# A change to a kernel

A Trainium2 kernel in Tile for eight cores. Each change is traced through the code before it is run; then its result is given, and at the end why.

## The inputs

From the reference program:

~~~python
D_MODEL = 2048
BATCH = 1
SEQ = 256
DEPTH = 1
GRID_W = 64
CTX_LEN = 256
RWKV_HEADS = 16
RWKV_HEAD_DIM = 64
RWKV_WIDTH = RWKV_HEADS * RWKV_HEAD_DIM
DECAY_LORA = 96
ICL_LORA = 96
GATE_LORA = 64
RWKV_GN_EPS = 64e-5
GLA_HEADS = 4
GLA_KEY_DIM = 128
GLA_VAL_DIM = 256
GLA_QK_WIDTH = GLA_HEADS * GLA_KEY_DIM
GLA_V_WIDTH = GLA_HEADS * GLA_VAL_DIM
GLA_GATE_LORA = 16
GLA_TAU = 16.0
GLA_CHUNK = 64
GLA_NORM_EPS = 1e-5
D_FF_RAW = -(-8 * D_MODEL // 3)
D_FF = -(-D_FF_RAW // 256) * 256
NORM_EPS = 1e-6
RWKV_SPLITS = (RWKV_WIDTH, RWKV_WIDTH, RWKV_WIDTH, DECAY_LORA, DECAY_LORA, ICL_LORA, ICL_LORA, GATE_LORA)
GLA_SPLITS = (GLA_QK_WIDTH, GLA_QK_WIDTH, GLA_V_WIDTH, GLA_V_WIDTH, GLA_GATE_LORA, GLA_GATE_LORA)
RWKV_IN = sum(RWKV_SPLITS)
MIX_IN = RWKV_IN + sum(GLA_SPLITS)
N_IN = MIX_IN + 2 * D_MODEL
kernel_name = 'hybrid_rwkv7_gla_gated_dit_block'
~~~

The reference program's inputs, by name, type and shape, before any split over the cores:

~~~text
x: bfloat16 [1, 256, 2048]
c: bfloat16 [1, 2048]
ctx: bfloat16 [1, 256, 2048]
c_ctx: bfloat16 [2048]
ada_w: bfloat16 [1, 2048, 12288]
ada_b: bfloat16 [1, 12288]
norm_pre_mix: bfloat16 [1, 2048]
norm_post_mix: bfloat16 [1, 2048]
norm_pre_ffn: bfloat16 [1, 2048]
norm_post_ffn: bfloat16 [1, 2048]
w_in: bfloat16 [1, 2048, 10720]
shift_mu: bfloat16 [1, 3520]
rwkv_w0: bfloat16 [1, 2, 1024]
rwkv_w2: bfloat16 [1, 2, 96, 1024]
rwkv_a0: bfloat16 [1, 2, 1024]
rwkv_a2: bfloat16 [1, 2, 96, 1024]
rwkv_g2: bfloat16 [1, 64, 1024]
rwkv_k_k: bfloat16 [1, 1024]
rwkv_k_a: bfloat16 [1, 1024]
rwkv_r_k: bfloat16 [1, 16, 64]
rwkv_ln_g: bfloat16 [1, 1024]
rwkv_ln_b: bfloat16 [1, 1024]
w_rwkv_up: bfloat16 [1, 1024, 2048]
gla_alpha_up: bfloat16 [1, 2, 16, 512]
gla_alpha_b: bfloat16 [1, 2, 512]
gla_norm_g: bfloat16 [1, 1024]
w_gla_up: bfloat16 [1, 1024, 2048]
w_out: bfloat16 [1, 2048, 2048]
ffn_w_gate: bfloat16 [1, 2048, 5632]
ffn_w_up: bfloat16 [1, 2048, 5632]
ffn_w_down: bfloat16 [1, 5632, 2048]
~~~

## The kernel

This version passes the check below. Parts that the changes do not touch are left out, as marked.

~~~python
import ml_dtypes
import numpy as np
import concourse.bass as bass
from concourse import mybir
GROUPS = [list(range(8))]
AF = mybir.ActivationFunctionType
OP = mybir.AluOpType
BF = mybir.dt.bfloat16
F32 = mybir.dt.float32
EXP_HALF = float(np.exp(-0.5))
def input_shard_spec():
    e = ("core_a", "core_b", "hbm")
    h = ("core_a", "core_b")
    return {
        "rwkv_w0": (None, None, e), "rwkv_a0": (None, None, e),
        "rwkv_w2": (None, None, None, e), "rwkv_a2": (None, None, None, e),
        "rwkv_g2": (None, None, e),
        "rwkv_k_k": (None, e), "rwkv_k_a": (None, e), "rwkv_ln_g": (None, e), "rwkv_ln_b": (None, e),
        "rwkv_r_k": (None, e, None),
        "w_rwkv_up": (None, None, e), "w_gla_up": (None, None, e), "w_out": (None, e, None),
        "ffn_w_gate": (None, None, e), "ffn_w_up": (None, None, e), "ffn_w_down": (None, e, None),
        "gla_alpha_up": (None, None, None, h), "gla_alpha_b": (None, None, h), "gla_norm_g": (None, e),
# ... lines 23 to 57 left out
def kernel(tc, ins, outs):
    nc = tc.nc
    V, S, T, Q = nc.vector, nc.scalar, nc.tensor, nc.gpsimd
    ds = bass.ds
    ins = {k: v[:] for k, v in ins.items()}
# ... lines 63 to 72 left out
    with tc.sbuf_pool(name="wpool", bufs=1) as wp, tc.sbuf_pool(name="tmp", bufs=1) as tp, \
# ... lines 74 to 78 left out
        def sb(shape, dt, name):
            size = int(np.prod(shape[1:])) * (2 if dt == BF else 4)
            if size <= 256:
                return tp.tile(shape, dt, name=name)
            cls = 512
            while cls < size:
                cls *= 2
            for odd in (544, 1056):
                if odd - 32 < size <= odd:
                    cls = odd
            if size > 512 * 10 and cls - size > 2048:
                cls = size
            q = pool_free.setdefault(cls, [])
            if q:
                tag = q.pop(0)
            else:
                pool_n[cls] = pool_n.get(cls, 0) + 1
                tag = f"c{cls}_{pool_n[cls]}"
            t_ = tp.tile(shape, dt, name=name, tag=tag)
            tile_tag[id(t_)] = (cls, tag, t_)
            return t_
        def free(*tiles):
            for t_ in tiles:
                cls, tag, _ = tile_tag.pop(id(t_))
                pool_free[cls].append(tag)
        def wt(shape, name):
            return wp.tile(shape, BF, name=name, tag="w", bufs=11)
        def acc(name):
            return pp.tile([128, 512], F32, name=name, tag="acc", bufs=2)
        def sm(name, dt=F32, n=512):
            return pp.tile([128, n], dt, name=name, tag="sm", bufs=6)
        alln = [0]
        def anyps(name):
            alln[0] += 1
            return acc(name) if alln[0] % 4 == 0 else sm(name)
        SYNC = mybir.DependencyInfo(mybir.DependencyClass.Sync, mybir.DependencyReason.DATA)
        def gate(ins_, after):
            if after is not None:
                tc.add_manual_dep(ins_.ins, after.ins.name, SYNC, reason="gate")
        load_gate = [None]
        def ld_(out, in_):
            r = nc.sync.dma_start(out=out, in_=in_)
            gate(r, load_gate[0])
            return r
        def mm(out, lhsT, rhs, start=True, stop=True):
            return T.matmul(out, lhsT, rhs, start=start, stop=stop)
        def tt(out, a, b, op, eng=None):
            (eng or V).tensor_tensor(out, a, b, op=op)
        def ts(out, a, s1, s2, o0, o1, eng=None):
            (eng or V).tensor_scalar(out, a, s1, s2, op0=o0, op1=o1)
        def ts1(out, a, s1, o0, eng=None):
            (eng or V).tensor_scalar(out, a, s1, None, op0=o0)
        def stt(out, a, s, b, o0, o1):
            V.scalar_tensor_tensor(out, a, s, b, op0=o0, op1=o1)
        def act(out, a, f, scale=1.0, bias=0.0, **kw):
            S.activation(out, a, f, bias=bias, scale=scale, **kw)
        def bc(ap, n):
            return ap.unsqueeze(2).broadcast_to([ap.shape[0], ap.shape[1], n])
        class Exchanges:
            def __init__(self, dsts, n):
                self.cm = tc.collective(replica_groups=GROUPS, shared_outs=dsts, sems=n)
                self.cc = self.cm.__enter__()
                self.n = 0
            def send(self, dst, src, **kw):
                rs = self.cc.sems[self.n]
                self.n += 1
                inc = self.cc.remote_dma_broadcast_einops(dst, src, remote_sem=rs, **kw)
                self.cc.wait_inc(rs, inc, acquire=[dst])
            def close(self):
                self.cm.__exit__(None, None, None)
# ... lines 149 to 162 left out
        def C(name, rows=slice(0, 128)):
            a, b = coff[name]
            return cst[rows, a:b]
        rows = {}
        nrow = {}
        def prm_rows(tile_, name, n, src, eng=None, cols=slice(0, 128)):
            key = id(tile_)
            a = nrow.get(key, 0)
            nrow[key] = a + n
            rows[name] = (tile_, a)
            if eng == "sp":
                ld_(tile_[a:a + n, cols], src)
            else:
                (eng or nc.gpsimd).dma_start(out=tile_[a:a + n, cols], in_=src)
# ... lines 177 to 192 left out
        L = sb([128, 8, 512], BF, "L")
# ... lines 194 to 232 left out
        def pc(name, j=0, n=1):
            tile_, a = rows[name]
            return (prmA if tile_ is prA else prmB if tile_ is prB else prmC)[:, a + j:a + j + n]
        def ada_cols(ws, name, lo, hi, ps=None):
            n = len(ws)
            for k in range(lo, hi):
                for s_, w in enumerate(ws):
                    for t in range(2):
                        o = (s_ * 2 + t) * 2
                        T.matmul(ps[:, o:o + 2], w[:, k, t * 128:(t + 1) * 128], cT[:, k, :],
                                 start=(k == 0 and o == 0), stop=(k == 15 and o == n * 4 - 2))
# ... lines 244 to 275 left out
        def dcols(n):
            a = dn[0]
            dn[0] += n
            return dcol[:, a:a + n]
# ... lines 280 to 308 left out
        def sq_act(k, a, b, c):
            act(sqj[:, a:b], xt[k // 2][:, k % 2, a:b], AF.Square, accum_out=ssx[:, k, c:c + 1])
        def sq_dve(k, a, b, c):
            xh = xt[k // 2][:, k % 2, a:b]
            V.scalar_tensor_tensor(sqv[:, 0:b - a], xh, 1.0, xh, op0=OP.mult, op1=OP.mult, accum_out=ssx[:, k, c:c + 1])
        def rs_(k):
            ts(rsx[:, k:k + 1], ssx[:, k, 0:1], ssx[:, k, 1:2], 1.0 / 2048, OP.add, OP.mult)
            Q.tensor_scalar(rsx[:, k:k + 1], rsx[:, k:k + 1], 1e-6, None, op0=OP.add)
            tt(rsx[:, k:k + 1], rsx[:, k:k + 1], mhalf[:, 0:1], OP.pow, Q)
        def scale_(k):
            ts1(xt[k // 2][:, k % 2, :], xt[k // 2][:, k % 2, :], rsx[:, k:k + 1], OP.mult)
        hTs = [wt([128, 8, 512], "hTa"), wt([128, 8, 512], "hTb")]
        def hTk(k, a, b):
            return hTs[k // 8][:, k % 8, a:b]
        tps = {}
        def trans(j, kg):
            ps = sm(f"xtp{j}{kg}", BF, 1024)
            for kq in range(4):
                k = 4 * kg + kq
                for t in range(2):
                    T.transpose(ps[:, kq * 256 + t * 128:kq * 256 + (t + 1) * 128], xt[j][:, t, k * 128:(k + 1) * 128], ident)
            tps[j, kg] = ps
        def evac(j, k, eng):
            o, i_ = hTk(k, j * 256, (j + 1) * 256), tps[j, k // 4][:, (k % 4) * 256:(k % 4 + 1) * 256]
            if eng == "V":
                ts(o, i_, s1[:, j, k:k + 1], b1[:, j, k:k + 1], OP.mult, OP.add)
            else:
                act(o, i_, AF.Identity, scale=s1[:, j, k:k + 1], bias=b1[:, j, k:k + 1])
# ... lines 337 to 383 left out
        def proj_k(ps, w, ks, lo=0, n=512):
            for k in ks:
                T.matmul(ps[:, 0:n], w[:, k, :], hTk(k, lo, lo + n), start=(k == 0), stop=(k == 15))
# ... lines 387 to 447 left out
        HP = (slice(0, 64), slice(64, 128))
        def mask(d, j):
            a = coff["masks"][0] + (d * 8 + j) * 64
            return cst[:, a:a + 64]
        def mask_b(d, j, n):
            return mask(d, j).unsqueeze(1).broadcast_to([128, n, 64])
        def c64(ap):
            return ap.rearrange("p (c t) -> p c t", t=64)
        def permuted(ap):
            return ap.rearrange("p (c r) -> p r c", r=4)
        def nat(ap):
            return ap.rearrange("p (r c) -> p r c", r=4)
        def col_rsqrt(ps_ap, n, name, mul, add, maxv=None):
            c_ = sb([128, n], F32, name + "c")
            if maxv is None:
                ts(c_[:], ps_ap, mul, add, OP.mult, OP.add)
            else:
                ts1(c_[:], ps_ap, maxv, OP.max)
            o = sb([128, n], F32, name + "r")
            tt(o[:], c_[:], mhalf[:, 0:n], OP.pow, Q)
            return o
        def shift_a(ps, name, col, segs):
            S.copy(pads[name][:, :, 1:257], ps[:, 0:segs * 256].rearrange("p (s t) -> p s t", t=256))
        def shift_b(cen, name, col, segs):
            pd = pads[name]
            sm_ = sb([128, segs, 256], BF, name + "sum")
            cen = sb([128, segs, 256], BF, name + "cen")
            tt(sm_[:], pd[:, :, 0:256], pd[:, :, 2:258], OP.add)
            ts1(cen[:], pd[:, :, 1:257], omu[:, col:col + 1], OP.mult)
            ts1(sm_[:], sm_[:], hmu[:, col:col + 1], OP.mult)
            out = sb([128, segs * 256], BF, name + "mix")
            tt(out[:].rearrange("p (s t) -> p s t", t=256), sm_[:], cen[:], OP.add)
            free(pd, cen, sm_)
            return out
        def tok64_mm(src, name):
            ps = sm(name + "ps")
            for c in range(8):
                for h in HP:
                    mm(ps[h, c * 64:(c + 1) * 64], src[h, c * 64:(c + 1) * 64], ident[h, h])
            return ps
        def tok64(src, name):
            ps = tok64_mm(src, name)
            o = sb([128, 512], BF, name)
            S.copy(o[:], ps[:])
            return o
        def blockmm(out, lhs, rhs, chunks, start=True, stop=True, oo=0, ro=0):
            for c in chunks:
                for h in HP:
                    mm(out[h, (c - oo) * 64:(c - oo + 1) * 64], lhs[h, c * 64:(c + 1) * 64],
                       rhs[h, (c - ro) * 64:(c - ro + 1) * 64], start=start, stop=stop)
# ... lines 498 to 500 left out
        proj_k(kps, wA[:, 1], range(16))
        kcen = shift_a(kps, "k", 1, 2)
        km = shift_b(kcen, "k", 1, 2)
        ptp4 = sm("ptp4", BF, 1024)
        T.transpose(ptp4[:, 0:64], prC[:], ident[0:64, 0:64])
# ... lines 506 to 508 left out
        act(sqk[:], km[:], AF.Square, scale=pc("k_k"))
        vps = acc("p_v")
        proj_k(vps, wB[:, 0], range(8))
        ps = sm("kss")
        for t in range(4):
            mm(ps[:, 2 * t:2 * t + 2], sqk[:, t * 128:(t + 1) * 128], C("headind"))
        rn = col_rsqrt(ps[:, 0:8], 8, "rn", None, None, 1e-24)
        proj_k(vps, wB[:, 0], range(8, 10))
        free(lo)
        dirs = [dict(), dict()]
        def tw_(d):
            tw = sb([48, 2, 512], BF, f"d{d}tw")
            act(tw[:], L[0:48, 2 * d:2 * d + 2, :], AF.Tanh)
            dirs[d]["tw"] = tw
        def zw(d):
            ps = sm(f"d{d}zw")
            for s_ in range(2):
                mm(ps[:], w2t[:, d, s_, :], dirs[d]["tw"][:, s_, :], start=(s_ == 0), stop=(s_ == 1))
            ld = sb([128, 512], F32, f"d{d}ld")
            act(ld[:], ps[:], AF.Tanh, scale=0.5, bias=hw0[:, d:d + 1])
            dirs[d]["ld"] = ld
            free(dirs[d]["tw"])
        def za(d):
            ps = sm(f"d{d}za")
            for s_ in range(2):
                mm(ps[:], a2t[:, d, s_, :], L[0:48, 4 + 2 * d + s_, :], start=(s_ == 0), stop=(s_ == 1))
            tha = sb([128, 512], BF, f"d{d}tha")
            act(tha[:], ps[:], AF.Tanh, scale=0.5, bias=ha0[:, d:d + 1])
            an = sb([128, 512], BF, f"d{d}an")
            ts(an[:], tha[:], -0.5, -0.5, OP.mult, OP.add, Q)
            dirs[d].update(tha=tha, an=an)
        def be0_(d):
            be0 = sb([128, 512], BF, f"d{d}be0")
            tt(be0[:], kk[:], dirs[d]["an"][:], OP.mult)
            dirs[d]["be0"] = be0
            free(dirs[d]["an"])
        def scan_(d):
            ld = dirs[d]["ld"]
            ts(ld[:], ld[:], -0.5 * EXP_HALF, -0.5 * EXP_HALF, OP.mult, OP.add)
            b = sb([128, 512], F32, f"d{d}b")
            if d == 0:
                V.tensor_tensor_scan(b[:], reset[:], ld[:], 0.0, op0=OP.mult, op1=OP.add)
            else:
                V.tensor_tensor_scan(b[:, ::-1], reset[:], ld[:, ::-1], 0.0, op0=OP.mult, op1=OP.add)
            dirs[d]["b"] = b
        def exps(d):
            D = dirs[d]
            lo_, hi_ = (1, 65) if d == 0 else (0, 64)
            Ep, b = Eps[d], D["b"]
            act(Ep[:, :, lo_:hi_], c64(b[:]), AF.Exp)
            Em = sb([128, 512], BF, f"d{d}Em")
            act(Em[:], b[:], AF.Exp, scale=-1.0)
            Wc = sb([128, 8], F32, f"d{d}Wc")
            act(Wc[:], c64(b[:])[:, :, 63 if d == 0 else 0], AF.Exp)
            free(D["ld"], b)
            D.update(Em=Em, Wc=Wc, Wprev=Ep[:, :, 0:64] if d == 0 else Ep[:, :, 1:65], Win=Ep[:, 4:8, lo_:hi_])
        def kd_(d):
            D = dirs[d]
            fk = sb([128, 512], BF, f"d{d}fk")
            ts(fk[:], D["tha"][:], hka, oka, OP.mult, OP.add)
            kd = sb([128, 512], BF, f"d{d}kd")
            tt(kd[:], km[:], fk[:], OP.mult)
            D.update(kd=kd)
            free(D["tha"], fk)
        def albe(d):
            D = dirs[d]
            al = sb([128, 512], BF, f"d{d}al")
            tt(c64(al[:]), c64(kk[:]), D["Wprev"], OP.mult)
            be = sb([128, 512], BF, f"d{d}be")
            tt(be[:], D["be0"][:], D["Em"][:], OP.mult)
            D.update(al=al, be=be)
            free(D["be0"])
        def ka_(d):
            D = dirs[d]
            ka = sb([128, 512], BF, f"d{d}ka")
            tt(ka[:], D["kd"][:], D["Em"][:], OP.mult)
            D.update(ka=ka)
            free(D["Em"])
        def rho_(d):
            D = dirs[d]
            rho = sb([128, 256], BF, f"d{d}rho")
            tt(c64(rho[:]), c64(rm[:]), D["Win"], OP.mult)
            D.update(rho=rho)
            free(Eps[d])
        def NT_mm(d):
            D = dirs[d]
            D["NTp"] = sm(f"e{d}NT")
            blockmm(D["NTp"], D["be"], D["al"], A8)
        def NT_ev(d):
            D = dirs[d]
            NT = sb([128, 512], BF, f"e{d}NTs")
            tt(c64(NT[:]), c64(D["NTp"][:]), mask_b(d, 0, 8), OP.mult)
            tt(c64(NT[:]), c64(NT[:]), C("ident2").unsqueeze(1).broadcast_to([128, 8, 64]), OP.add)
            TbT = sb([128, 512], BF, f"e{d}TbT0")
            tt(c64(TbT[:]), c64(NT[:]), mask_b(d, 2, 8), OP.mult)
            D.update(NT=NT, TbT=TbT)
        def Tb0(d):
            D = dirs[d]
            D["Tb"] = tok64(D["TbT"], f"e{d}Tb")
        def LK_(d):
            D = dirs[d]
            ps = sm(f"e{d}LK")
            blockmm(ps, D["ka"], D["al"], A8)
            LK = sb([128, 512], BF, f"e{d}LKs")
            tt(c64(LK[:]), c64(ps[:]), mask_b(d, 0, 8), OP.mult)
            D["LK"] = LK
        def M_(d):
            D = dirs[d]
            ps = sm(f"e{d}M")
            blockmm(ps, D["ka"], D["rho"], X4, oo=4, ro=4)
            for c in X4:
                for h in HP:
                    mm(ps[h, 256 + (c - 4) * 64:256 + (c - 3) * 64], D["be"][h, c * 64:(c + 1) * 64], D["rho"][h, (c - 4) * 64:(c - 3) * 64])
            M = sb([128, 512], BF, f"e{d}Ms")
            tt(c64(M[:]), c64(ps[:]), mask_b(d, 1, 8), OP.mult)
            D["M"] = M
        def tk(d, a, b):
            D = dirs[d]
            if a == "al":
                D["AZ"] = sb([128, 8, 2, 64], BF, f"e{d}AZ")
                ps = tok64_mm(D[a], f"e{d}{b}")
                S.copy(D["AZ"][:, :, 0, :], c64(ps[:]))
            else:
                D[b] = tok64(D[a], f"e{d}{b}")
            if a != "be":
                free(D[a])
        def Z_(d):
            D = dirs[d]
            ps = sm(f"e{d}Z")
            blockmm(ps, D["LK"], vtok, A8)
            S.copy(D["AZ"][:, :, 1, :], c64(ps[:]))
            free(D["LK"])
        def lev_W(d, l):
            D = dirs[d]
            ps = sm(f"i{d}{l}W")
            blockmm(ps, D["NT"], D["Tb"], A8)
            W = sb([128, 512], BF, f"i{d}{l}Ws")
            tt(c64(W[:]), c64(ps[:]), mask_b(d, 3 + l, 8), OP.mult)
            D["W"] = W
        def lev_T(d, l):
            D = dirs[d]
            W, Tb, TbT = D["W"], D["Tb"], D["TbT"]
            if l < 4:
                ps = sm(f"i{d}{l}T")
                blockmm(ps, TbT, W, A8)
                nb = sb([128, 512], BF, f"i{d}{l}nb")
                S.copy(nb[:], ps[:])
            ps = sm(f"i{d}{l}TT")
            blockmm(ps, W, TbT, A8)
            nT = sb([128, 512], BF, f"i{d}{l}nT")
            S.copy(nT[:], ps[:])
            free(W, TbT)
            if l < 4:
                free(Tb)
                D["Tb"] = nb
            D["TbT"] = nT
        def f_AU(d, hf):
            D = dirs[d]
            if hf == 0:
                D["AU"] = sb([128, 8, 2, 64], BF, f"f{d}AU")
            ps = sm(f"f{d}AU{hf}")
            for c in range(4 * hf, 4 * hf + 4):
                o = (c - 4 * hf) * 128
                for h in HP:
                    mm(ps[h, o:o + 128], D["TbT"][h, c * 64:(c + 1) * 64], D["AZ"][h, c].rearrange("p a b -> p (a b)"))
            (S.copy if hf == 0 else V.tensor_copy)(D["AU"][:, 4 * hf:4 * hf + 4].rearrange("p a b c -> p (a b c)"), ps[:])
        identrow = sb([128, 512], BF, "identrow")
        Q.tensor_copy(c64(identrow[:]), C("ident2").unsqueeze(1).broadcast_to([128, 8, 64]))
        def f_P(d):
            D = dirs[d]
            ps = sm(f"f{d}PT")
            mm(ps[:], ident, identrow[:], True, False)
            for c in A8:
                for h in HP:
                    mm(ps[h, c * 64:(c + 1) * 64], D["AU"][h, c, 0], D["bt"][h, c * 64:(c + 1) * 64], False, c == 7)
            PT = sb([128, 512], BF, f"f{d}PTs")
            S.copy(PT[:], ps[:])
            D["PT"] = PT
        def f_R(d):
            D = dirs[d]
            ps = sm(f"f{d}Rh")
            mm(ps[:, 0:256], ident, D["rho"][:], True, False)
            for c in X4:
                x_ = c - 4
                for h in HP:
                    mm(ps[h, x_ * 64:(x_ + 1) * 64], D["AU"][h, c, 0], D["M"][h, 256 + x_ * 64:256 + (x_ + 1) * 64], False, c == 7)
            Rh = sb([128, 256], BF, f"f{d}Rhs")
            V.tensor_copy(Rh[:], ps[:, 0:256])
            D["Rh"] = Rh
        G = dict()
        gdir = [dict(), dict()]
        def g_z(d):
            ps = sm(f"gz{d}")
            for s_ in range(4):
                mm(ps[:], gl_t[96:100, 4 * d + s_, :], L[96:100, 4 * d + s_, :], start=(s_ == 0), stop=(s_ == 3))
            gdir[d]["z"] = ps
        def g_sp():
            for d in range(2):
                ps = gdir[d]["z"]
                sp = sb([128, 512], F32, f"gsp{d}")
                act(sp[:, 0:256], ps[:, 0:256], AF.Softplus, scale=-1.0, bias=nab[:, d:d + 1])
                act(permuted(sp[:, 256:512]), nat(ps[:, 256:512]), AF.Softplus, scale=-1.0, bias=nab[:, d:d + 1])
                gdir[d]["sp"] = sp
        def g_scan(d):
            sp = gdir[d]["sp"]
            cx = sb([128, 257], F32, f"g{d}cx")
            cb = sb([128, 256], F32, f"g{d}cb")
            if d == 0:
                Q.memset(cx[:, 256:257], 0.0)
                V.tensor_tensor_scan(cx[:, 0:256][:, ::-1], onesb[:], sp[:, 0:256][:, ::-1], 0.0, op0=OP.mult, op1=OP.add)
                V.tensor_tensor_scan(cb[:], reset[:, 0:256], sp[:, 256:512], 0.0, op0=OP.mult, op1=OP.add)
            else:
                Q.memset(cx[:, 0:1], 0.0)
                V.tensor_tensor_scan(cx[:, 1:257], onesb[:], sp[:, 0:256], 0.0, op0=OP.mult, op1=OP.add)
                V.tensor_tensor_scan(cb[:, ::-1], reset[:, 0:256], sp[:, 256:512][:, ::-1], 0.0, op0=OP.mult, op1=OP.add)
            gdir[d].update(cx=cx, cb=cb)
        def g_rb(d):
            cb = gdir[d]["cb"]
            mid = 31 if d == 0 else 32
            rb = sb([128, 256], F32, f"g{d}rb")
            tt(c64(rb[:]), c64(cb[:]), c64(cb[:])[:, :, mid:mid + 1].broadcast_to([128, 4, 64]), OP.subtract, Q)
            gdir[d]["rb"] = rb
        def g_exp(d):
            E_ = gdir[d]
            cx, cb, rb = E_["cx"], E_["cb"], E_["rb"]
            mid, end = (31, 63) if d == 0 else (32, 0)
            cxe = cx[:, 1:257] if d == 0 else cx[:, 0:256]
            exx = sb([128, 256], BF, f"g{d}ex")
            act(exx[:], cxe, AF.Exp, scale=-1.0 / 16)
            eq = sb([128, 256], BF, f"g{d}eq")
            ek = sb([128, 256], BF, f"g{d}ek")
            act(eq[:], rb[:], AF.Exp, scale=-1.0 / 16)
            act(ek[:], rb[:], AF.Exp, scale=1.0 / 16)
            m_ = c64(cb[:])[:, :, mid]
            e_ = c64(rb[:])[:, :, end]
            fac = sb([128, 4], F32, f"g{d}fac")
            f0 = sb([128, 4], F32, f"g{d}f0")
            act(f0[:], m_, AF.Exp, scale=-1.0 / 16)
            Q.memset(fac[:], 0.0)
            if d == 0:
                tt(fac[:, 0:3], e_[:, 0:3], m_[:, 1:4], OP.add, Q)
            else:
                tt(fac[:, 1:4], e_[:, 1:4], m_[:, 0:3], OP.add, Q)
            act(fac[:], fac[:], AF.Exp, scale=-1.0 / 16)
            E_.update(exx=exx, eq=eq, ek=ek, fac=fac, f0=f0)
            free(E_["sp"], cx, cb, rb)
        def g_kx(d):
            E_ = gdir[d]
            kx = sb([128, 512], BF, f"g{d}kx")
            tt(kx[:, 0:256], G["gk"][:, 0:256], E_["exx"][:], OP.mult, Q)
            tt(kx[:, 256:512], G["gk"][:, 256:512], E_["ek"][:], OP.mult, Q)
            E_["kx"] = kx
            free(E_["exx"], E_["ek"])
        def g_qx(d):
            E_ = gdir[d]
            qx = sb([128, 256], BF, f"g{d}qx")
            tt(qx[:], G["gq"][:], E_["eq"][:], OP.mult, Q)
            E_["qx"] = qx
            free(E_["eq"])
        def g_kt(d):
            E_ = gdir[d]
            ps = sm(f"g{d}kt")
            for t in range(4):
                mm(ps[:, t * 128:(t + 1) * 128], E_["kx"][:, t * 128:(t + 1) * 128], ident)
            kt = sb([128, 4, 128], BF, f"g{d}kts")
            S.copy(kt[:], ps[:].rearrange("p (t v) -> p t v", v=128))
            E_["kt"] = kt
        def g_k(a, b):
            if a == 0:
                G["psk"] = acc("p_gk")
            proj_k(G["psk"], wC[:, 0], range(a, b))
            if b == 16:
                gk = sb([128, 512], BF, "gk")
                S.copy(gk[:, 0:256], G["psk"][:, 0:256])
                S.copy(permuted(gk[:, 256:512]), nat(G["psk"][:, 256:512]))
                G["gk"] = gk
        def g_v(a, b):
            if a == 0:
                G["psv"] = acc("p_gv")
            proj_k(G["psv"], wC[:, 1], range(a, b))
            if b == 16:
                gvm = sb([128, 512], BF, "gvm")
                S.copy(gvm[:, 0:256], G["psv"][:, 0:256])
                S.copy(permuted(gvm[:, 256:512]), nat(G["psv"][:, 256:512]))
                G["gvm"] = gvm
        def g_vt():
            ps = sm("gvt")
            for t in range(4):
                mm(ps[:, t * 128:(t + 1) * 128], G["gvm"][:, t * 128:(t + 1) * 128], ident)
            gvt = sb([128, 4, 128], BF, "gvt_s")
            S.copy(gvt[:], ps[:].rearrange("p (t v) -> p t v", v=128))
            gve = G["gve"]
            for e in range(2):
                Q.tensor_copy(gve[e][HP[e]], gvt[HP[e], 2:4, :])
            G.update(gvt=gvt)
            free(G["gvm"])
        def g_q(a, b):
            if a == 0:
                G["psq"] = acc("p_gq")
            proj_k(G["psq"], wD[:, 0], range(a, b), 256, 256)
            if b == 16:
                gq = sb([128, 256], BF, "gq")
                act(permuted(gq[:]), nat(G["psq"][:, 0:256]), AF.Copy, scale=float(128 ** -0.5))
                G["gq"] = gq
        def g_g(a, b):
            if a == 0:
                G["psg"] = acc("p_gg")
            proj_k(G["psg"], wD[:, 1], range(a, b), 256, 256)
            if b == 16:
                gth = sb([128, 256], F32, "gth")
                act(permuted(gth[:]), nat(G["psg"][:, 0:256]), AF.Tanh, scale=0.5)
                gsil = sb([128, 256], F32, "gsil")
                stt(permuted(gsil[:]), permuted(gth[:]), 1.0, nat(G["psg"][:, 0:256]), OP.add, OP.mult)
                free(gth)
                G["gsil"] = gsil
        def g_att():
            ps = sm("gatt")
            for d in range(2):
                for c in range(4):
                    o = (d * 2 + c // 2) * 64
                    mm(ps[HP[c % 2], o:o + 64], gdir[d]["kx"][:, 256 + c * 64:256 + (c + 1) * 64], gdir[d]["qx"][:, c * 64:(c + 1) * 64])
            att = G["att"]
            for d in range(2):
                for e in range(2):
                    tt(att[HP[e], d, :, e, :], ps[HP[e], d * 128:(d + 1) * 128].rearrange("p (a t) -> p a t", t=64),
                       mask(d, 1)[HP[e]].unsqueeze(1).broadcast_to([64, 2, 64]), OP.mult)
        def g_zero():
            G["att"] = sb([128, 2, 2, 2, 64], BF, "att")
            Q.memset(G["att"][:], 0.0)
            G["gve"] = [sb([128, 2, 128], BF, "gve0"), sb([128, 2, 128], BF, "gve1")]
            for e in range(2):
                Q.memset(G["gve"][e][HP[1 - e]], 0.0)
        cords = [[0, 1, 2, 3], [3, 2, 1, 0]]
        def g_S(d, i):
            D = gdir[d]
            cord = cords[d]
            ps = sm(f"gS{d}{i}")
            s_ = sb([128, 128], BF, f"gs{d}_{i}")
            if i == 0:
                for t in range(2):
                    mm(ps[:, 0:128], D["kt"][:, t, :], G["gvt"][:, t, :], t == 0, t == 1)
                ts1(s_[:], ps[:, 0:128], D["f0"][:, cord[0]:cord[0] + 1], OP.mult)
            else:
                c = cord[i - 1]
                mm(ps[:, 0:128], D["kt"][:, 2 + c // 2, :], G["gve"][c % 2][:, c // 2, :], True, False)
                mm(ps[:, 0:128], ident, D[f"s{c}"][:], False, True)
                ts1(s_[:], ps[:, 0:128], D["fac"][:, c:c + 1], OP.mult)
            D[f"s{cord[i]}"] = s_
        def g_o():
            ops = sm("o_gla")
            for pr in range(2):
                o = ops[:, pr * 128:(pr + 1) * 128]
                for d in range(2):
                    mm(o, G["gvt"][:, 2 + pr, :], G["att"][:, d, pr].rearrange("p a b -> p (a b)"), d == 0, False)
                for e in range(2):
                    c = 2 * pr + e
                    for d in range(2):
                        mm(ops[:, c * 64:(c + 1) * 64], gdir[d][f"s{c}"][:], gdir[d]["qx"][:, c * 64:(c + 1) * 64], False, d == 1 and e == 1)
            gsq = sb([128, 256], BF, "gsq")
            act(gsq[:], ops[:, 0:256], AF.Square)
            og = sb([128, 256], F32, "og")
            stt(og[:], ops[:, 0:256], pc("ng"), G["gsil"][:], OP.mult, OP.mult)
            G.update(gsq=gsq, og=og)
        def g_ss():
            ps = sm("gss")
            for t in range(2):
                mm(ps[:, t:t + 1], G["gsq"][:, t * 128:(t + 1) * 128], onesb[:, 0:1])
            gss = sb([128, 2], F32, "gss_s")
            V.tensor_copy(gss[:], ps[:, 0:2])
            exB.send(gsa[:], gss[:], repeat="R p a -> S p R a")
        def g_rs():
            gsm = sb([128, 2, 8], F32, "gsm")
            tt(gsm[:], gsa[:].rearrange("p r a -> p a r"), pmask[:].unsqueeze(1).broadcast_to([128, 2, 8]), OP.mult)
            gst = sb([128, 2], F32, "gst")
            V.reduce_sum(gst[:], gsm[:], axis=mybir.AxisListType.X)
            G["grs"] = col_rsqrt(gst[:], 2, "grs", 1.0 / 256, 1e-5)
        yb_op = [None]
        def g_y():
            grb = sb([128, 2, 128], BF, "grb")
            ts1(grb[:], bc(G["grs"][:], 128), 0.5, OP.mult)
            ps = sm("grbp")
            for t in range(2):
                mm(ps[:, t * 128:(t + 1) * 128], grb[:, t, :], ident)
            yb = sb([128, 256], BF, "yb")
            yb_op[0] = V.tensor_tensor(nat(yb[:]), permuted(G["og"][:]), permuted(ps[:, 0:256]), op=OP.mult)
            exB.send(YB[:], yb[:], repeat="R p f -> S p R f")
        gth2 = [sb([128, 2, 256], BF, f"gate{j}") for j in range(2)]
        gps = {}
        def gate_mm(j, a, b):
            if a == 0:
                gps[j] = acc(f"p_gate{j}")
            for i in range(a, b):
                t, k = i // 16, i % 16
                T.matmul(gps[j][:, t * 256:(t + 1) * 256], wG[j][:, k, t * 128:(t + 1) * 128], hTk(k, 256, 512), start=(k == 0), stop=(k == 15))
            if b == 32:
                act(gth2[j][:], gps[j][:].rearrange("p (t f) -> p t f", t=2), AF.Tanh, scale=0.5)
        m2 = sb([128, 8, 8], F32, "m2")
        gsa = sb([128, 8, 2], F32, "gsa")
        YB = sb([128, 8, 256], BF, "YB")
        YA = sb([128, 8, 256], BF, "YA")
        fill = []
        def F(n=1):
            for _ in range(n):
                if fill:
                    fill.pop(0)()
        tw_(0)
        za(0)
        zw(0)
        tw_(1)
        proj_k(vps, wB[:, 0], range(10, 13))
        rnb = sb([128, 8, 64], BF, "rnb")
        V.tensor_copy(rnb[:], bc(rn[:], 64))
        ps = sm("knb")
        for t in range(4):
            mm(ps[:, t * 128:(t + 1) * 128], rnb[:, 2 * t:2 * t + 2, :].rearrange("p a b -> p (a b)"), ident)
        scan_(0)
        kk = sb([128, 512], BF, "kk")
        stt(kk[:], km[:], pc("k_k"), ps[:], OP.mult, OP.mult)
        free(sqk, rnb)
        za(1)
        proj_k(vps, wB[:, 0], range(13, 16))
        zw(1)
        rps = acc("p_r")
        proj_k(rps, wB[:, 1], range(16), 256, 256)
        be0_(0)
        exps(0)
        albe(0)
        NT_mm(0)
        fill += [lambda i=i: g_k(i, i + 1) for i in range(16)]
        fill += [lambda i=i: g_q(i, i + 2) for i in range(0, 16, 2)]
        fill += [lambda i=i: g_v(i, i + 1) for i in range(16)]
        fill += [lambda i=i: g_g(i, i + 2) for i in range(0, 16, 2)]
        scan_(1)
        shift_a(vps, "v", 2, 2)
        F(2)
        exps(1)
        NT_ev(0)
        Tb0(0)
        F(1)
        shift_a(rps, "r", 0, 1)
        be0_(1)
        lev_W(0, 0)
        albe(1)
        F(1)
        NT_mm(1)
        lev_T(0, 0)
        kd_(0)
        NT_ev(1)
        F(1)
        lev_W(0, 1)
        Tb0(1)
        ka_(0)
        F(1)
        lev_T(0, 1)
        lev_W(1, 0)
        F(1)
        vm = shift_b(None, "v", 2, 2)
        lev_W(0, 2)
        lev_T(1, 0)
        F(1)
        tk(0, "al", "at")
        lev_W(1, 1)
        lev_T(0, 2)
        F(1)
        vtok = tok64(vm, "vtok")
        lev_W(0, 3)
        F(1)
        kd_(1)
        lev_T(1, 1)
        LK_(0)
        F(1)
        ka_(1)
        lev_W(1, 2)
        lev_T(0, 3)
        F(2)
        Z_(0)
        lev_W(0, 4)
        rm = shift_b(None, "r", 0, 1)
        F(1)
        lev_T(1, 2)
        rho_(0)
        F(2)
        g_z(0)
        g_z(1)
        g_sp()
        tk(1, "al", "at")
        lev_W(1, 3)
        lev_T(0, 4)
        F(2)
        LK_(1)
        rho_(1)
        g_scan(0)
        lev_T(1, 3)
        F(2)
        tk(0, "be", "bt")
        g_scan(1)
        g_rb(0)
        g_rb(1)
        Z_(1)
        f_AU(0, 0)
        lev_W(1, 4)
        F(2)
        M_(0)
        f_AU(0, 1)
        exB = Exchanges([m2[:], gsa[:], YB[:], YA[:]], 4)
        g_zero()
        lev_T(1, 4)
        F(3)
        f_P(0)
        M_(1)
        tk(1, "be", "bt")
        f_R(0)
        F(2)
        f_AU(1, 0)
        f_AU(1, 1)
        g_exp(0)
        tk(0, "ka", "kt")
        F(2)
        f_P(1)
        tk(1, "ka", "kt")
        f_R(1)
        F(100)
        g_exp(1)
        g_kx(0)
        g_qx(0)
        g_kx(1)
        g_qx(1)
        ps = sm("g2ps")
        for s_ in range(8):
            mm(ps[:, 0:256], gl_t[64:72, s_, :], L[64:72, s_, 256:512], start=(s_ == 0), stop=(s_ == 7))
        gout = sb([128, 256], BF, "gout")
        S.copy(gout[:], ps[:, 0:256])
        free(L)
        fill += [lambda: g_vt(), lambda: g_kt(0), lambda: g_kt(1), g_att]
        for i in range(4):
            fill += [lambda i=i: g_S(0, i), lambda i=i: g_S(1, i)]
        fill += [lambda i=i: gate_mm(0, i, i + 4) for i in range(0, 32, 4)]
        for D in dirs:
            free(D["AZ"], D["NT"], D["Tb"], D["TbT"], D["be"], D["rho"])
        free(identrow)
        order = [[0, 1, 2, 3, 4, 5, 6, 7], [3, 2, 1, 0, 7, 6, 5, 4]]
        St = [None, None]
        st_ps = [sm("stf"), sm("stb")]
        for i in range(8):
            for d in range(2):
                D = dirs[d]
                c = order[d][i]
                cs = slice(c * 64, (c + 1) * 64)
                D[f"S{i}"] = St[d]
                if i < 7:
                    ps = st_ps[d]
                    for h in HP:
                        mm(ps[h, cs], D["kt"][h, cs], vtok[h, cs], True, False)
                        mm(ps[h, cs], D["bt"][h, cs], D["AU"][h, c, 1], False, i == 0)
                    if i > 0:
                        for h in HP:
                            mm(ps[h, cs], D["PT"][h, cs], St[d][h, :], False, True)
                    nS = sb([128, 64], BF, f"S{d}{i}")
                    ts1(nS[:], ps[:, cs], D["Wc"][:, c:c + 1], OP.mult)
                    St[d] = nS
                F(1)
        yps = sm("yps")
        for x_ in range(4):
            c = x_ + 4
            cs = slice(c * 64, (c + 1) * 64)
            xs = slice(x_ * 64, (x_ + 1) * 64)
            for d in range(2):
                D = dirs[d]
                i = order[d].index(c)
                for h in HP:
                    mm(yps[h, xs], vtok[h, cs], D["M"][h, xs], d == 0, False)
                    mm(yps[h, xs], D["AU"][h, c, 1], D["M"][h, 256 + x_ * 64:256 + (x_ + 1) * 64], False, False)
                    mm(yps[h, xs], D[f"S{i}"][h, :], D["Rh"][h, xs], False, d == 1)
        ysb = sb([128, 256], BF, "ysb")
        V.tensor_copy(ysb[:], yps[:, 0:256])
        ksum = sb([128, 256], BF, "ksum2")
        tt(ksum[:], dirs[0]["kd"][:, 256:512], dirs[1]["kd"][:, 256:512], OP.add)
        F(1)
        ps = sm("ycp")
        mm(ps[:, 0:256], C("center"), ysb[:])
        ysq = sb([128, 256], BF, "ysq")
        act(ysq[:], ps[:, 0:256], AF.Square)
        g_o()
        rk = sb([128, 256], BF, "rk")
        stt(rk[:], rm[:], pc("r_k"), ksum[:], OP.mult, OP.mult)
        ps2 = sm("bon")
        ps3 = sm("yvar")
        for t in range(2):
            mm(ps3[:, 2 * t:2 * t + 2], ysq[:, t * 128:(t + 1) * 128], C("headmean"))
        yr = col_rsqrt(ps3[:, 0:4], 4, "yr", 1.0, 64e-5)
        mm(ps2[:, 0:256], C("headones"), rk[:])
        g_ss()
        yc = sb([128, 256], F32, "yc")
        ts1(yc[:], ps[:, 0:256], pc("ln_g"), OP.mult)
        bonus = sb([128, 256], BF, "bonus")
        tt(bonus[:], ps2[:, 0:256], vm[:, 256:512], OP.mult)
        ts1(bonus[:], bonus[:], pc("ln_b"), OP.add)
        F(2)
        yrb = sb([128, 4, 64], BF, "yrb")
        V.tensor_copy(yrb[:], bc(yr[:], 64))
        ps = sm("yrbp")
        for t in range(2):
            mm(ps[:, t * 128:(t + 1) * 128], yrb[:, 2 * t:2 * t + 2, :].rearrange("p a b -> p (a b)"), ident)
        F(1)
        tt(yc[:], yc[:], ps[:, 0:256], OP.mult)
        tt(yc[:], yc[:], bonus[:], OP.add)
        ya = sb([128, 256], BF, "ya")
        tt(ya[:], yc[:], gout[:], OP.mult)
        g_rs()
        exB.send(YA[:], ya[:], repeat="R p f -> S p R f")
        F(100)
        g_y()
        a2ps = sm("adaps2")
        gate_mm(1, 0, 32)
        ada_cols(ada2, "2", 0, 16, a2ps)
        mod2 = sb([128, 8], F32, "mod2")
        tt(mod2[:], a2ps[:, 0:16].rearrange("p (a b) -> p a b", b=2)[:, :, 0], pc("adab", 4, 8), OP.add)
        load_gate[0] = yb_op[0]
        exB.send(m2[:], mod2[:], repeat="R p a -> S p R a")
        exB.close()
        for D in gdir:
            free(D["kx"], D["qx"], D["kt"])
        free(ysb, ysq, yc, yrb, bonus, gout, ksum, rk, rm, vm, km, kk, vtok)
        free(*[G[n] for n in ("gk", "gq", "gvt", "att", "og", "gsq", "gsil")])
        for D in dirs:
            free(D["M"], D["AU"], D["PT"], D["Rh"], D["bt"], D["kt"], D["kd"])
        gv = ins["ffn_w_gate"][0].rearrange("(k p) n -> p k n", p=128)
        uv = ins["ffn_w_up"][0].rearrange("(k p) n -> p k n", p=128)
        wF = [[None] * 4, [None] * 4]
        def load_F(hf, q):
            w = wt([128, 4, 2, 352], f"wF{hf}{q}")
            ld_(w[:, :, 0, :], gv[:, 4 * q:4 * q + 4, hf * 352:hf * 352 + 352])
            ld_(w[:, :, 1, :], uv[:, 4 * q:4 * q + 4, hf * 352:hf * 352 + 352])
            wF[hf][q] = w
        wN = []
        dv = ins["ffn_w_down"][0]
        KD = [(0, 128), (128, 128), (256, 96), (352, 128), (480, 128), (608, 96)]
        def load_N(j):
            w = wt([128, 2, 2048], f"wN{j}")
            for i in range(2):
                a, n = KD[2 * j + i]
                ld_(w[0:n, i], dv[a:a + n])
            wN.append(w)
        for q in range(4):
            load_F(0, q)
        mT = sb([128, 2, 256], BF, "mT")
        mb = sb([128, 2, 256], F32, "mb")
        ma = sb([128, 2, 256], F32, "ma")
        for j, Y in ((0, YA), (1, YB)):
            ps = acc(f"p_up{j}")
            for t in range(2):
                for k in range(8):
                    T.matmul(ps[:, t * 256:(t + 1) * 256], wU[:, j, k, t * 128:(t + 1) * 128], Y[:, k, :], start=(k == 0), stop=(k == 7))
            pv = ps[:].rearrange("p (a b) -> p a b", b=256)
            if j == 0:
                stt(mb[:], gth2[j][:], 1.0, pv, OP.add, OP.mult)
            else:
                for t in range(2):
                    tk_ = slice(t * 128, t * 128 + 128)
                    stt(ma[:, :, tk_], gth2[j][:, :, tk_], 1.0, pv[:, :, tk_], OP.add, OP.mult)
                    tt(mT[:, :, tk_], ma[:, :, tk_], mb[:, :, tk_], OP.add)
        free(ma, mb, YA, YB, *gth2)
        def sec2(j):
            return m2[:, :, 2 * j:2 * j + 2]
        def k16(ap):
            return ap.rearrange("p (r t) -> p r t", t=2)
        gxc = sb([128, 128], BF, "gxc")
        sh2 = sb([128, 16], F32, "sh2")
        s2 = sb([128, 16], F32, "s2")
        GX = [sb([128, 512], F32, "GX0"), sb([128, 512], F32, "GX1")]
        def mod_cols():
            tt(k16(gxc[:, 0:16]), sec2(0), k16(pc("npost", 0, 16)), OP.mult)
            tt(k16(gxc[:, 16:32]), sec2(3), k16(pc("npostF", 0, 16)), OP.mult)
            V.tensor_copy(k16(sh2[:]), sec2(1))
            ts1(k16(s2[:]), sec2(2), 1.0, OP.add)
            tt(s2[:], s2[:], pc("npreF", 0, 16), OP.mult)
            ptg = sm("gxt", BF, 1024)
            for j in range(2):
                T.transpose(ptg[0:16, 128 * j:128 * j + 128], gxc[:, 16 * j:16 * j + 16], ident)
            gr = sb([16, 256], BF, "gxr")
            V.tensor_copy(gr[:], ptg[0:16, 0:256])
            for j in range(2):
                ps = sm(f"gxb{j}")
                for c in range(4):
                    mm(ps[:, c * 128:(c + 1) * 128], csl[:, c * 128:(c + 1) * 128], gr[:, 128 * j:128 * j + 128])
                if j == 0:
                    V.tensor_copy(GX[j][:], ps[:])
                else:
                    S.copy(GX[j][:], ps[:])
        zlast = [None]
        def token_reduce(name, kt, lhs, rhs, scale, ex, rcv, mid=None):
            part = sb([128, 2, 2, 1024], BF, "part")
            zp = sm(name + "z")
            for half in range(2):
                for t in range(2):
                    for g in range(2):
                        ps = acc(f"{name}{half}{t}{g}") if g == 0 else sm(f"{name}{half}{t}{g}")
                        for k in range(kt):
                            T.matmul(ps[:], lhs(k, t), rhs(k, half * 2 + g), start=(k == 0), stop=(k == kt - 1))
                        if g == 0:
                            act(part[:, half, t, 0:512], ps[:], AF.Copy, scale=scale)
                        else:
                            ts1(part[:, half, t, 512:1024], ps[:], scale, OP.mult)
                ex.send(rcv[:, half], part[:, half], rearrange="R (S q) t f -> S (R q) t f")
            if mid is not None:
                mid()
            for half in range(2):
                for g in range(2):
                    fg = half * 2 + g
                    for t in range(2):
                        zlast[0] = T.matmul(zp[32 * fg:32 * fg + 32, :], C("sel")[:, t * 32:(t + 1) * 32], rcv[:, half, t, g * 512:(g + 1) * 512],
                                 start=(t == 0), stop=(t == 1))
            free(part, rcv)
            return zp
        def row_rstd(src, name, junk):
            ssq = sb([128, 1], F32, name + "ss")
            act(junk, src, AF.Square, accum_out=ssq[:])
            ps = sm(name + "sp")
            mm(ps[:, 0:1], gind[:], ssq[:])
            return col_rsqrt(ps[:, 0:1], 1, name, 1.0 / 2048, 1e-6)
        junk = sb([128, 512], BF, "junk")
        rcv = sb([128, 2, 2, 1024], BF, "rcv")
        H2 = sb([128, 8, 16, 32], BF, "H2")
        ex = Exchanges([rcv[:], H2[:]], 3)
        z = token_reduce("wo", 2, lambda k, t: mT[:, k, t * 128:(t + 1) * 128], lambda k, g: wO[:, k, g * 512:(g + 1) * 512], 0.5, ex, rcv, mod_cols)
        load_gate[0] = zlast[0]
        for q in range(3):
            load_F(1, q)
        rz = row_rstd(z[:], "rz", junk[:])
        x2 = sb([128, 512], F32, "x2")
        stt(x2[:], z[:], rz[:], GX[0][:], OP.mult, OP.mult)
        tt(x2[:], x2[:], xres[:], OP.add)
        r2 = row_rstd(x2[:], "r2", junk[:])
        hn = sb([128, 512], BF, "hn")
        ts1(hn[:], x2[:], r2[:], OP.mult)
        ps = sm("hnt", BF, 1024)
        for c in range(4):
            T.transpose(ps[:, c * 128:(c + 1) * 128], hn[:, c * 128:(c + 1) * 128], ident)
        h2f = sb([128, 16, 32], F32, "h2f")
        h2 = sb([128, 16, 32], BF, "h2")
        pv = ps[:, 0:512].rearrange("p (c g i) -> p g c i", c=4, g=4)
        tt(h2f[:].rearrange("p (g c) i -> p g c i", c=4), pv,
           s2[:].rearrange("p (g c) -> p g c", c=4).unsqueeze(3).broadcast_to([128, 4, 4, 32]), OP.mult)
        load_gate[0] = V.tensor_tensor(h2[:], h2f[:], bc(sh2[:], 32), op=OP.add)
        ex.send(H2[:], h2[:], repeat="R p k i -> S p R k i")
        ex.close()
        rcv2 = sb([128, 2, 2, 1024], BF, "rcv2")
        XO = sb([128, 8, 512], BF, "XO")
        ex = Exchanges([rcv2[:], XO[:]], 3)
        free(h2f, h2, hn)
        load_F(1, 3)
        for j in range(3):
            load_N(j)
        load_gate[0] = None
        def rhs2(k):
            return H2[:, :, k, :].rearrange("p r (t q) -> p t r q", t=2)
        actT = sb([128, 6, 256], BF, "actT")
        for j in range(6):
            ps = anyps(f"ff{j}")
            n = KD[j][1]
            a = (j % 3) * 128
            for gu in range(2):
                for k in range(16):
                    T.matmul(ps[0:n, gu * 256:(gu + 1) * 256], wF[j // 3][k // 4][:, k % 4, gu, a:a + n], rhs2(k), start=(k == 0), stop=(k == 15))
            fth = sb([128, 256], F32, f"fth{j}")
            act(fth[0:n], ps[0:n, 0:256], AF.Tanh, scale=0.5)
            stt(fth[0:n], fth[0:n], 1.0, ps[0:n, 0:256], OP.add, OP.mult)
            stt(actT[0:n, j, :], fth[0:n], 0.5, ps[0:n, 256:512], OP.mult, OP.mult)
            free(fth)
        free(H2)
        def dl(k, t):
            return actT[0:KD[k][1], k, t * 128:(t + 1) * 128]
        def dr(k, g):
            return wN[k // 2][0:KD[k][1], k % 2, g * 512:(g + 1) * 512]
        z = token_reduce("dn", 6, dl, dr, 1.0, ex, rcv2)
        rz = row_rstd(z[:], "rf", junk[:])
        x3 = sb([128, 512], F32, "x3")
        stt(x3[:], z[:], rz[:], GX[1][:], OP.mult, OP.mult)
        xo = sb([128, 512], BF, "xo")
        tt(xo[:], x3[:], x2[:], OP.add)
        ex.send(XO[:], xo[:], repeat="R p f -> S p R f")
        ex.close()
        ov = outs[0][0].rearrange("(t r q) (g f) -> g t q r f", t=2, r=8, g=4)
        for g in range(4):
            for t in range(2):
                eng = nc.sync if t == 0 else nc.scalar
                eng.dma_start(out=ov[g, t], in_=XO[32 * g + 16 * t:32 * g + 16 * t + 16])
        ms.__exit__(None, None, None)
~~~

## The check

Each version is built for the chip and then run in the instruction-level simulator with its race detector on. The run must end, and the outputs must be finite and agree with the reference within bounds. A version can fail by a data race, a semaphore race, a deadlock, NaN or inf, wrong values, a read of memory that it has not written, or a refusal by the build. The simulator fills memory that was never written with NaN and refuses most reads of bytes that still belong to an earlier tile. Tile gives a tile its slot at its first write; tiles of one tag take their slots in the order in which the code first writes them, while other ready work may be reordered; a deadlock over slots is found when the kernel is built.

## Change 1, to the kernel above

~~~diff
--- before.py
+++ after.py
@@ -925,123 +925,99 @@
         kk = sb([128, 512], BF, "kk")
         stt(kk[:], km[:], pc("k_k"), ps[:], OP.mult, OP.mult)
         free(sqk, rnb)
+        zw(1)
+        exps(0)
         za(1)
         proj_k(vps, wB[:, 0], range(13, 16))
-        zw(1)
+        scan_(1)
         rps = acc("p_r")
         proj_k(rps, wB[:, 1], range(16), 256, 256)
         be0_(0)
-        exps(0)
         albe(0)
         NT_mm(0)
+        exps(1)
         fill += [lambda i=i: g_k(i, i + 1) for i in range(16)]
         fill += [lambda i=i: g_q(i, i + 2) for i in range(0, 16, 2)]
-        fill += [lambda i=i: g_v(i, i + 1) for i in range(16)]
-        fill += [lambda i=i: g_g(i, i + 2) for i in range(0, 16, 2)]
-        scan_(1)
-        shift_a(vps, "v", 2, 2)
-        F(2)
-        exps(1)
+        F(3)
         NT_ev(0)
         Tb0(0)
         F(1)
-        shift_a(rps, "r", 0, 1)
         be0_(1)
+        albe(1)
         lev_W(0, 0)
-        albe(1)
+        shift_a(vps, "v", 2, 2)
         F(1)
         NT_mm(1)
         lev_T(0, 0)
-        kd_(0)
         NT_ev(1)
         F(1)
+        Tb0(1)
         lev_W(0, 1)
-        Tb0(1)
-        ka_(0)
-        F(1)
+        shift_a(rps, "r", 0, 1)
+        kd_(0)
         lev_T(0, 1)
         lev_W(1, 0)
-        F(1)
-        vm = shift_b(None, "v", 2, 2)
+        ka_(0)
         lev_W(0, 2)
         lev_T(1, 0)
         F(1)
+        lev_W(1, 1)
+        vm = shift_b(None, "v", 2, 2)
+        lev_T(0, 2)
         tk(0, "al", "at")
-        lev_W(1, 1)
-        lev_T(0, 2)
-        F(1)
-        vtok = tok64(vm, "vtok")
         lev_W(0, 3)
-        F(1)
-        kd_(1)
         lev_T(1, 1)
         LK_(0)
+        lev_W(1, 2)
+        vtok = tok64(vm, "vtok")
+        kd_(1)
+        lev_T(0, 3)
         F(1)
+        lev_W(0, 4)
         ka_(1)
-        lev_W(1, 2)
-        lev_T(0, 3)
-        F(2)
+        lev_T(1, 2)
         Z_(0)
-        lev_W(0, 4)
+        lev_W(1, 3)
         rm = shift_b(None, "r", 0, 1)
-        F(1)
-        lev_T(1, 2)
+        tk(1, "al", "at")
+        lev_T(0, 4)
+        LK_(1)
         rho_(0)
-        F(2)
-        g_z(0)
-        g_z(1)
-        g_sp()
-        tk(1, "al", "at")
-        lev_W(1, 3)
-        lev_T(0, 4)
-        F(2)
-        LK_(1)
+        lev_T(1, 3)
+        tk(0, "be", "bt")
+        lev_W(1, 4)
+        M_(0)
+        f_AU(0, 0)
+        f_AU(0, 1)
+        Z_(1)
         rho_(1)
-        g_scan(0)
-        lev_T(1, 3)
-        F(2)
-        tk(0, "be", "bt")
-        g_scan(1)
-        g_rb(0)
-        g_rb(1)
-        Z_(1)
-        f_AU(0, 0)
-        lev_W(1, 4)
-        F(2)
-        M_(0)
-        f_AU(0, 1)
+        lev_T(1, 4)
+        tk(0, "ka", "kt")
+        f_P(0)
+        M_(1)
+        f_R(0)
+        f_AU(1, 0)
+        f_AU(1, 1)
+        tk(1, "be", "bt")
         exB = Exchanges([m2[:], gsa[:], YB[:], YA[:]], 4)
         g_zero()
-        lev_T(1, 4)
-        F(3)
-        f_P(0)
-        M_(1)
-        tk(1, "be", "bt")
-        f_R(0)
-        F(2)
-        f_AU(1, 0)
-        f_AU(1, 1)
-        g_exp(0)
-        tk(0, "ka", "kt")
-        F(2)
+        g_z(0)
         f_P(1)
+        g_z(1)
         tk(1, "ka", "kt")
         f_R(1)
-        F(100)
-        g_exp(1)
-        g_kx(0)
-        g_qx(0)
-        g_kx(1)
-        g_qx(1)
+        g_sp()
+        F(20)
         ps = sm("g2ps")
         for s_ in range(8):
             mm(ps[:, 0:256], gl_t[64:72, s_, :], L[64:72, s_, 256:512], start=(s_ == 0), stop=(s_ == 7))
         gout = sb([128, 256], BF, "gout")
         S.copy(gout[:], ps[:, 0:256])
         free(L)
-        fill += [lambda: g_vt(), lambda: g_kt(0), lambda: g_kt(1), g_att]
-        for i in range(4):
-            fill += [lambda i=i: g_S(0, i), lambda i=i: g_S(1, i)]
+        fill += [lambda: (g_v(0, 2), g_scan(0)), lambda: (g_v(2, 4), g_scan(1)), lambda: (g_v(4, 6), g_rb(0)), lambda: (g_v(6, 8), g_rb(1)),
+                 lambda: (g_v(8, 10), g_exp(0)), lambda: (g_v(10, 12), g_kx(0), g_qx(0)), lambda: (g_v(12, 14), g_exp(1)), lambda: (g_v(14, 16), g_kx(1), g_qx(1)),
+                 lambda: g_vt(), lambda: g_g(0, 4), lambda: g_kt(0), lambda: g_g(4, 8), lambda: g_kt(1), lambda: g_S(0, 0), lambda: g_S(1, 0), lambda: g_att()]
+        fill += [lambda: g_S(0, 1), lambda: g_S(1, 1), lambda: (g_S(0, 2), g_S(1, 2)), lambda: (g_S(0, 3), g_S(1, 3)), lambda: g_g(8, 16)]
         fill += [lambda i=i: gate_mm(0, i, i + 4) for i in range(0, 32, 4)]
         for D in dirs:
             free(D["AZ"], D["NT"], D["Tb"], D["TbT"], D["be"], D["rho"])
@@ -1083,12 +1059,11 @@
         V.tensor_copy(ysb[:], yps[:, 0:256])
         ksum = sb([128, 256], BF, "ksum2")
         tt(ksum[:], dirs[0]["kd"][:, 256:512], dirs[1]["kd"][:, 256:512], OP.add)
-        F(1)
+        F(2)
         ps = sm("ycp")
         mm(ps[:, 0:256], C("center"), ysb[:])
         ysq = sb([128, 256], BF, "ysq")
         act(ysq[:], ps[:, 0:256], AF.Square)
-        g_o()
         rk = sb([128, 256], BF, "rk")
         stt(rk[:], rm[:], pc("r_k"), ksum[:], OP.mult, OP.mult)
         ps2 = sm("bon")
@@ -1096,20 +1071,23 @@
         for t in range(2):
             mm(ps3[:, 2 * t:2 * t + 2], ysq[:, t * 128:(t + 1) * 128], C("headmean"))
         yr = col_rsqrt(ps3[:, 0:4], 4, "yr", 1.0, 64e-5)
+        F(1)
         mm(ps2[:, 0:256], C("headones"), rk[:])
-        g_ss()
+        F(1)
         yc = sb([128, 256], F32, "yc")
         ts1(yc[:], ps[:, 0:256], pc("ln_g"), OP.mult)
         bonus = sb([128, 256], BF, "bonus")
         tt(bonus[:], ps2[:, 0:256], vm[:, 256:512], OP.mult)
         ts1(bonus[:], bonus[:], pc("ln_b"), OP.add)
-        F(2)
+        F(1)
+        g_o()
         yrb = sb([128, 4, 64], BF, "yrb")
         V.tensor_copy(yrb[:], bc(yr[:], 64))
         ps = sm("yrbp")
         for t in range(2):
             mm(ps[:, t * 128:(t + 1) * 128], yrb[:, 2 * t:2 * t + 2, :].rearrange("p a b -> p (a b)"), ident)
-        F(1)
+        g_ss()
+        F(2)
         tt(yc[:], yc[:], ps[:, 0:256], OP.mult)
         tt(yc[:], yc[:], bonus[:], OP.add)
         ya = sb([128, 256], BF, "ya")
~~~

### Trace

1. Hunks, in order.
 - Hunk 1, lead-in: `zw(1)`, `exps(0)`, `scan_(1)` and `exps(1)` move up (tags c2048 and c1024, tiles `Eps`).
 - Hunk 1, fill list: `g_v` and `g_g` leave the first list, and `F(2)` becomes `F(3)`, now ahead of `shift_a(vps...)` (PSUM tag "acc", 2 slots).
 - Hunk 1, levels: `lev_*`, `tk`, `LK_`, `Z_`, `M_`, `f_*` are re-interleaved (tag "sm", 6 slots; c1024, c2048).
 - Hunk 1, gates: `g_z`/`g_sp` move behind `g_zero`; `g_scan`, `g_rb`, `g_exp`, `g_kx`, `g_qx` move into fill lambdas that run in the state loop.
 - Hunk 2: `F(1)` becomes `F(2)`; `g_o()` leaves.
 - Hunk 3: several `F` calls are added; `g_o` and `g_ss` move later.

2. Lead-in names. `zw(1)` reads `dirs[1]["tw"]`, set by the earlier `tw_(1)`. `exps(0)` reads `D["b"]` from `scan_(0)`, which precedes `kk`. `scan_(1)` follows `zw(1)`, and `exps(1)` follows `scan_(1)`. `be0_(1)` needs `an` from `za(1)` and `kk`, both earlier. `albe(1)` follows `be0_(1)` and needs `Em` and `Wprev` from `exps(1)`. Every name is set first.

3. Accumulators. Order of first writes: p_v, p_r, p_gk, p_gq, p_gv, p_gg, p_gate0. At `F(3)`, `g_k(0,1)` first writes p_gk while p_v and p_r are both unread; their readers `shift_a(vps...)` and `shift_a(rps...)` are traced later. Is this a slot deadlock? p_gk needs p_v's release, which is the `S.copy` in `shift_a`. That copy needs only the `vps` matmuls (complete at `range(13, 16)`) and `pads["v"]`. On ACT the copy is traced behind `Tb0(0)`'s `S.copy`, which needs `Tb0` matmuls on PE, traced behind `g_k`. With strict program order on PE that would be a cycle. However, slots are given at first write and other ready work may pass a blocked write: `Tb0(0)` uses tag "sm" and reads nothing from p_gk, so it and the copy can be scheduled first. No instruction on the path to the copy reads p_gk, so the dependency graph has no cycle. This forward wait remains the riskiest item.

4. Later accumulators. `F` pops before `F(20)`: 3, then 1 after `Tb0(0)`, after `shift_a(vps...)`, after `NT_ev(1)`, after `lev_T(1, 0)`, after `lev_T(0, 3)`: 8 in all. The list holds 16 + 8 = 24, and `F(20)` takes the remaining 16, stopping on `if fill`. So p_gq comes after `shift_a(rps...)`, and `gk` and `gq` exist before any `g_kx` or `g_qx`. p_gv is evacuated at `g_v(14, 16)`, p_gg begins two items on, and `gate_mm(0, 0, 4)` follows `g_g(8, 16)`. At most two are live.

5. Level order. Direction 0: W0 T0 W1 T1 W2 T2 W3 T3 W4 T4. Direction 1: W0 (after `Tb0(1)`), T0, W1, T1, W2, T2, W3, T3, W4, T4. Each `lev_T(d,l)` sits between its own W and the next. `f_AU(0, ...)` follows `lev_T(0, 4)`, `tk(0, "al", "at")` and `Z_(0)`; `f_AU(1, ...)` follows `lev_T(1, 4)` and `Z_(1)`. `f_P` follows the `bt` of its direction and `f_R` follows `M_`.

6. Use after free. `tk(0, "al", "at")` does `free(D[a])`, yet `LK_(0)` still reads `D["al"]`. Can a tile on that tag come between? Class c1024 is a FIFO, so its length matters. Live tiles are counted from the point after `gth2`: `za(0)` 2; `rnb` and `kk` 4, then 2; `exps(0)` 3; `za(1)` 5; `albe(0)` 6; `exps(1)` 7; `NT_ev(0)` and `Tb0(0)` 10; `albe(1)` 11; `lev_T(0,0)` 14, then 11; `NT_ev(1)`, `Tb0(1)`, `lev_W(0,1)` 15; `kd_(0)` 17, then 15; `lev_T(0,1)` 14; `lev_W(1,0)` 15; `ka_(0)` 15; `lev_W(0,2)` 16; `lev_T(1,0)` 18, then 15; `lev_W(1,1)` 16; `vm` 19, then 17; `lev_T(0,2)` 19, then 16. The peak is 19 and 16 are live, so at least 3 free tags stand ahead of `al`.

7. After that free: `lev_W(0,3)` takes one, `lev_T(1,1)` takes two (nb, nT), then `LK_(0)` runs `blockmm(ps, D["ka"], D["al"], A8)` before `sb(..."LKs")`. At worst LK itself takes `al`'s tag, and its write already needs `ps`, hence those reads. For direction 1 the peak is 20 with 17 live at `tk(1, "al", "at")`: three tags ahead, and only `lev_T(0,4)`'s nT comes before `LK_(1)`. That closes it.

8. Other frees. `M_(0)` and `M_(1)` read `ka` before `tk(d, "ka", "kt")` frees it. `rho_` frees `Eps[d]` after `albe(d)` and its own read. `free(L)` follows both `g_z` calls and g2ps. `g_exp` frees sp, cx, cb, rb after its reads.

9. Fill in the loop: 8 × 2 = 16 `F(1)` calls, and the first two added source lines hold 8 lambdas and the third holds 8: `g_vt`, `g_g(0,4)`, `g_kt(0)`, `g_g(4,8)`, `g_kt(1)`, `g_S(0,0)`, `g_S(1,0)`, `g_att`. First trip: `g_v(0,2)` and `g_scan(0)`, with sp from `g_sp`. Middle: `g_exp(0)` in item 5, after `g_rb(0)`; `g_kx(0)` in item 6. Last: `g_att`, with both kx/qx and `G["att"]` from `g_zero`. `g_vt` comes after `g_v(14, 16)` and uses `G["gve"]`.

10. After the loop: `F(2)` pops S(0,1), S(1,1); `F(1)` both i = 2; `F(1)` both i = 3; `F(1)` `g_g(8, 16)`, which sets `gsil`. Only then does `g_o()` read `s0..s3` and `gsil`. The count meets exactly. `F(2)` after `g_ss` pops two `gate_mm` calls; `F(100)` pops the rest.

11. "sm" slots: around `g_sp`, gz0 and gz1 plus one transient, 3. In the loop stf and stb plus a transient, 3. Afterwards ycp, yvar, bon and a `g_S` tile, at most 4. All below 6. The outer `ps` is not rebound by the functions, which have their own.

12. Exchanges: send order stays gsa, YA, YB, m2, so `self.n` gives 0 to 3 as before. `g_rs` still follows `g_ss`; `exB` exists before both.

13. Space: c2048 holds two AZ, two AU and two sp at worst, the same six as before. c1024 rises to 22 above the base near `F(20)`; cb and rb now come after nine tiles are freed, whereas earlier they overlapped them. No growth appears.

14. Accumulation and operands: no matmul flag, shape or engine changes; each moved group keeps its own PSUM tile. The `pads`, `Eps` and weight setup lines are left out.

15. Weighing. The popped counts land exactly, and the early-freed `al` is read before its tag can be taken by anything harmful. The riskiest new access is p_gk's first write at `F(3)`, closed by `S.copy(pads[name][:, :, 1:257], ...)`, which depends on nothing in p_gk. The forecast is a pass, with a slot deadlock there as the leading alternative.

Verdict before the run: it passes the check (chance of passing: 79 in 100).

### Result

The version deadlocked.

~~~text
concourse.bass_interp.DeadlockException: Deadlock detected!
Tile p_gk_748 (needed by I-749, InstMatmult from kernel.py::386) is waiting for a slot of tag 'acc' of pool 'psum' (bufs=2); all of that tag's slots are held by p_r_703, p_v_621.
Tile wO_588 (needed by I-589, InstDMACopy from kernel.py::120) is waiting for a slot of tag 'w' of pool 'wpool' (bufs=11); all of that tag's slots are held by ada2_558, ada3_560, ada4_562, ada5_564, hTa_297, hTb_298, wC_552, wD_553, wG0_566, wG1_568, wU_585.
If the tiles on a line above must be live at the same time, raise bufs= for their tag or give some of them another tag.
Core 0, ins I-750, InstMatmult from kernel.py::386 deadlocked waiting for instruction I-749, InstMatmult from kernel.py::386 to start in instruction I-750
Core 0, ins I-751, InstMatmult from kernel.py::386 deadlocked waiting for instruction I-750, InstMatmult from kernel.py::386 to start in instruction I-751
Core 0, ins I-758, InstMatmult from kernel.py::124 deadlocked waiting for instruction I-751, InstMatmult from kernel.py::386 to start in instruction I-758
Core 0, ins I-759, InstMatmult from kernel.py::124 deadlocked waiting for instruction I-758, InstMatmult from kernel.py::124 to start in instruction I-759
Core 0, ins I-760, InstMatmult from kernel.py::124 deadlocked waiting for instruction I-758, InstMatmult from kernel.py::124 to start in instruction I-760
Core 0, ins I-762, InstMatmult from kernel.py::124 deadlocked waiting for instruction I-761, InstMatmult from kernels/tile_own_8
~~~

## Trying a fix

Step 3 drew this cycle but let other work pass: PE holds I-758, `Tb0(0)`'s first matmul, behind I-749 to I-751, the `F(3)` matmuls of p_gk. ACT's copy releasing p_v follows `Tb0(0)`'s copy. `shift_a(vps...)` must precede `F(3)`; wO's wait is downstream.

~~~diff
--- before.py
+++ after.py
@@ -939,4 +939,5 @@
         fill += [lambda i=i: g_k(i, i + 1) for i in range(16)]
         fill += [lambda i=i: g_q(i, i + 2) for i in range(0, 16, 2)]
+        shift_a(vps, "v", 2, 2)
         F(3)
         NT_ev(0)
@@ -946,5 +947,4 @@
         albe(1)
         lev_W(0, 0)
-        shift_a(vps, "v", 2, 2)
         F(1)
         NT_mm(1)
~~~

The copy of `vps` now waits only for its finished projection and for ACT work that needs nothing of p_gk, so p_gk gets p_v's slot. p_gq starts only in `F(20)`, after `shift_a(rps...)`; p_gv, p_gg and p_gate0 follow evacuations. The move allocates nothing, so tag order is unchanged. What remains is a hidden fault in the reshuffled tags, mainly the early-freed `al` (three free tags ahead by count), or in space that left-out lines decide. Chance of passing: 85 in 100.

The patched version passed the check.

The pass confirms that the earlier read of p_v cures the fault: p_gk gets its slot, and the untouched wO wait goes too. That I-758 belongs to `Tb0(0)` is read from the traced order; the message gives only the `mm` line. The words "must precede `F(3)`" ask for more than the cause does: by the same argument a place after `F(3)` but ahead of `Tb0(0)` would also let the copy run, since no ScalarE work fed by the held matmuls would stand before it; that order was not run. The added copy and the removed late one were run only together. The patch adds no wait beyond what two slots require, and gives up only the late place of the copy on ScalarE. The patched version was not run on a chip.

## Why change 1 failed

Tiles of tag "acc" get their slots at first write, in the order of the code, and under this kernel's `tc.manual_schedule` a matmul without a slot holds back the TensorE work traced behind it. With `bufs=2` and two tiles unread, the reads that empty at least one of them must therefore not depend, even through another engine's order, on the third tile's first write or on matmuls traced after it. Here `shift_a(rps, "r", 0, 1)`, which empties p_r, is traced later still, so it could not free a slot either. Before the change, `shift_a(vps, "v", 2, 2)` stood ahead of the first `F(2)`, so the slot was freed by work traced earlier. That the copy also waits its turn on ScalarE is likely: the printed part of the message shows only the TensorE leg.

On a chip. The build stops while the instructions are being ordered, so no program exists and nothing reaches a chip.

The trace in hindsight. Step 3 went wrong. It found the right place and even wrote "With strict program order on PE that would be a cycle", then dismissed it with "`Tb0(0)` uses tag "sm" and reads nothing from p_gk, so it and the copy can be scheduled first". It assumed, unchecked, that later matmuls overtake one that lacks a slot; the message shows the opposite. The passing kernel's own order was evidence to weigh.

Step 4 stands for the later accumulators that it covers: p_gq is indeed after `shift_a(rps...)`, and from there on at most two are live. It does not cover the stretch from `F(3)` to `shift_a(vps...)`, where p_v, p_r and p_gk are three in traced order. Step 10's count of pops stands. Step 15 repeats step 3's error: it calls p_gk's first write "closed" by a copy "which depends on nothing in p_gk", although that copy is traced behind work held up by that very write. It ranked this deadlock as the leading alternative but gave 79 for a pass. The patched version passed with the rest of the reordering in place, so the early-freed `al` of steps 6 and 7 did no harm in the check.

To carry over. When a change moves the first write of a PSUM tile ahead of a read that empties another tile of its tag, count the tag's unread tiles in traced order. In a kernel that fixes TensorE's order, as with `tc.manual_schedule`, if the tag is full, and the reads that empty each of its tiles wait, by data or by the order of their own engine, for matmuls traced at or after that first write, expect a slot deadlock.
